# A change to a kernel

A Trainium2 kernel in Tile for eight cores. Each change is traced through the code before it is run; then its result is given, and at the end why.

## The inputs

From the reference program:

~~~python
D_MODEL = 1024
BATCH = 1
SEQ = 512
DEPTH = 2
GRID_W = 64
CTX_LEN = 256
HEAD_DIM = 64
N_Q_HEADS = 8
N_KV_HEADS = 2
GQA_GROUP = N_Q_HEADS // N_KV_HEADS
Q_W = N_Q_HEADS * HEAD_DIM
KV_W = N_KV_HEADS * HEAD_DIM
F_GROUPS = 8
F_GROUP_DIM = 64
F_W = F_GROUPS * F_GROUP_DIM
HYB_IN = Q_W + 2 * KV_W + F_W
HYB_OUT = Q_W + F_W
ROPE_HALF = HEAD_DIM // 2
ROPE_THETA = 10000.0
Q_BLOCK = 128
CONV_DIM = D_MODEL
CONV_WIDTH = 31
FFN_DIM = 2816
FFN_CONV_WIDTH = 3
N_EVEN = (DEPTH + 1) // 2
N_ODD = DEPTH // 2
NORM_EPS = 1e-6
LN_EPS = 1e-5
kernel_name = "hybrid_fourier_gqa_conformer_dit"
_drawn_inputs = setup_float32
def setup_float32(seed: int = 0) -> dict:
    key = jax.random.key(0)
    ks = jax.random.split(key, 32)
    D = D_MODEL
    nrm = lambda k, shape, s: jax.random.normal(k, shape, jnp.float32) * s
    return {
        "x": nrm(ks[0], (BATCH, SEQ, D), 1.0),
        "c": nrm(ks[1], (BATCH, D), 1.0),
        "ctx": nrm(ks[2], (BATCH, CTX_LEN, D), 1.0),
        "c_ctx": nrm(ks[3], (D,), 1.0),
        "w_ada": nrm(ks[4], (DEPTH, D, 6 * D), D ** -0.5),
        "b_ada": nrm(ks[5], (DEPTH, 6 * D), 0.02),
        "g_mix": 1.0 + nrm(ks[6], (DEPTH, D), 0.02),
        "g_ffn": 1.0 + nrm(ks[7], (DEPTH, D), 0.02),
        "w_in_hyb": nrm(ks[8], (N_EVEN, D, HYB_IN), D ** -0.5),
        "q_gain": 1.0 + nrm(ks[9], (N_EVEN, HEAD_DIM), 0.02),
        "k_gain": 1.0 + nrm(ks[10], (N_EVEN, HEAD_DIM), 0.02),
        "w_out_hyb": nrm(ks[11], (N_EVEN, HYB_OUT, D), HYB_OUT ** -0.5),
        "w_pw1": nrm(ks[12], (N_ODD, D, 2 * CONV_DIM), D ** -0.5),
        "b_pw1": nrm(ks[13], (N_ODD, 2 * CONV_DIM), 0.02),
        "w_cdw": nrm(ks[14], (N_ODD, CONV_WIDTH, CONV_DIM), CONV_WIDTH ** -0.5),
        "b_cdw": nrm(ks[15], (N_ODD, CONV_DIM), 0.02),
        "ln_g": 1.0 + nrm(ks[16], (N_ODD, CONV_DIM), 0.02),
        "ln_b": nrm(ks[17], (N_ODD, CONV_DIM), 0.02),
        "w_pw2": nrm(ks[18], (N_ODD, CONV_DIM, D), CONV_DIM ** -0.5),
        "b_pw2": nrm(ks[19], (N_ODD, D), 0.02),
        "w_up": nrm(ks[20], (DEPTH, D, 2 * FFN_DIM), D ** -0.5),
        "w_fdw": nrm(ks[21], (DEPTH, FFN_CONV_WIDTH, 2 * FFN_DIM), FFN_CONV_WIDTH ** -0.5),
        "b_fdw": nrm(ks[22], (DEPTH, 2 * FFN_DIM), 0.02),
        "w_down": nrm(ks[23], (DEPTH, FFN_DIM, D), FFN_DIM ** -0.5),
    }
def setup_float32(seed=0):
    import zlib
    import numpy as np
    out = dict(_drawn_inputs(seed))
    spreads = {}
    factors = {'ctx': 3.195,
     'g_mix': 5.769,
     'g_ffn': 2.938,
     'q_gain': 8.0,
     'k_gain': 8.0,
     'b_pw1': 25.416,
     'b_cdw': 24.659,
     'ln_g': 43.594,
     'ln_b': 45.8,
     'b_pw2': 28.682,
     'b_fdw': 3.673}
    for name, (base, spread) in spreads.items():
        noise = np.random.default_rng([zlib.crc32(name.encode()), seed]).standard_normal(out[name].shape)
        drawn = base * np.exp(spread * noise) if base else spread * noise
        out[name] = __import__('jax').numpy.asarray(drawn.astype(out[name].dtype))
    for name, factor in factors.items():
        out[name] = (out[name] * factor).astype(out[name].dtype)
    return out
def setup_inputs():
    return {k: jnp.asarray(v).astype(jnp.bfloat16) for k, v in setup_float32(0).items()}
~~~

## The kernel

This version passes the check below. Parts that the changes do not touch are left out, as marked.

~~~python
import contextlib
import math
import numpy as np
import ml_dtypes
from concourse import mybir, bass
F32 = mybir.dt.float32
F32R = mybir.dt.float32r
BF = mybir.dt.bfloat16
ACT = mybir.ActivationFunctionType
ALU = mybir.AluOpType
AX = mybir.AxisListType
ENG = mybir.EngineType
G = [list(range(8))]
CN = [(0, 1), (1, 3), (3, 5), (5, 8)]
CR = [(0, 2), (2, 4), (4, 6), (6, 7), (7, 8)]
def input_shard_spec():
    return {}
def _rope_tables():
    inv = 1.0 / (10000.0 ** (np.arange(0, 32, 2, dtype=np.float32) / 32))
    inv = np.concatenate([inv, inv])
    row = inv[:, None] * np.arange(8, dtype=np.float32)[None]
    col = inv[:, None] * np.arange(64, dtype=np.float32)[None]
    t = np.concatenate([np.tile(row, (4, 1)), np.tile(col, (4, 1))], 1)
    return np.concatenate([np.cos(t), np.sin(t)], 1).astype(np.float32)
def _rot_t():
    r = np.zeros((128, 128), np.float32)
    for h in range(4):
        b = 32 * h
        for m in range(16):
            r[b + m, b + m + 16] = -1.0
            r[b + 16 + m, b + m] = 1.0
    return np.ascontiguousarray(r.T)
def kernel(tc, ins, outs):
# ... lines 34 to 47 left out
    def gate_on(inst, on):
        tc.add_manual_dep(inst.ins, on.ins.name, mybir.DependencyInfo(mybir.DependencyClass.Sync, mybir.DependencyReason.DATA), reason="gate")
        return inst
    with contextlib.ExitStack() as stack:
# ... lines 52 to 55 left out
        def T(shape, dt, name, tag=None):
            return pool.tile(shape, dt, name=name, tag=tag or name)
        def TA(shape, dt, name, tag=None):
            return pool_a.tile(shape, dt, name=name, tag=tag or name)
        va1 = TA([32, 128], BF, "va1")
        vr = TA([96, 128], BF, "vr")
        vb = TA([96, 128], BF, "vb")
        vc = TA([16, 352], BF, "vc")
        xo = TA([96, 1024], BF, "xo")
        cst = T([128, 576], BF, "cst")
        ident = cst[:, 0:128]
        dft64 = cst[:, 128:256]
        i2t = cst[:, 384:448]
        rotc = cst[:, 448:576]
        tab = TA([128, 2, 72], F32, "tab")
        wa1 = TA([128, 8, 256], BF, "wa1")
        xn = TA([128, 6, 1024], BF, "xn")
        win = TA([128, 8, 256], BF, "win")
        rope = TA([128, 2, 8, 64], F32, "rope")
        fc = TA([128, 4, 1024], BF, "fc")
        wa2 = T([128, 8, 1280], BF, "wa2")
# ... lines 77 to 83 left out
        s.dma_start(out=xo[64:96, :], in_=ins["ctx"][0, bass.ds(pid * 32, 32), :])
        nc.sync.dma_start(out=cst[:], in_=bfc[:, :])
        nc.sync.dma_start(out=xn[:, 0:2], in_=xv[:, 0:2])
        s.preload_act_table_set("natural_log_exp_and_others")
        nc.sync.dma_start(out=xo[0:64, :], in_=ins["x"][0, bass.ds(pid * 64, 64), :])
        nc.sync.dma_start(out=wa1[:], in_=ins["w_ada"][0, :, bass.ds(pid * 256, 256)].rearrange("(k p) f -> p k f", p=128))
        nc.sync.dma_start(out=xn[:, 2:4], in_=xv[:, 2:4])
        nc.sync.dma_start(out=win[:, :, 0:64], in_=wiv[:, :, bass.ds(pid * 64, 64)])
        nc.sync.dma_start(out=win[:, :, 64:128], in_=wiv[:, :, bass.ds(kvh * 64 + 512, 64)])
        g.dma_start(out=va1[16:32, :], in_=ins["g_mix"][:, :].rearrange("i (b p) -> (i b) p", p=128))
        g.dma_start(out=tab[:].rearrange("p a b -> p (a b)"), in_=tabd[:, :])
        g.dma_start(out=vb[:], in_=ins["b_ada"][:, :].rearrange("i (b p) -> (i b) p", p=128))
        g.dma_start(out=vr[43:44, 0:64], in_=ins["q_gain"][:, :])
        g.dma_start(out=vr[43:44, 64:128], in_=ins["k_gain"][:, :])
        g.dma_start(out=vr[44:45, 0:64], in_=ins["k_gain"][:, :])
        for p0 in (0, 64):
            g.tensor_copy(out=rope[p0:p0 + 32], in_=tab[p0:p0 + 32, :, 0:8].unsqueeze(3).to_broadcast([32, 2, 8, 64]))
            g.tensor_copy(out=rope[p0 + 32:p0 + 64], in_=tab[p0 + 32:p0 + 64, :, 8:72].unsqueeze(2).to_broadcast([32, 2, 8, 64]))
        epst = T([128, 6], F32, "epst")
        v.memset(epst[:, 0:1], 1e-6)
        v.memset(epst[:, 1:2], 1e-5)
        v.memset(epst[:, 2:3], 0.0)
        v.memset(epst[0:64, 2:3], -math.log(8.0))
        v.memset(epst[:, 3:4], 0.0)
        onesb = T([128, 128], BF, "onesb")
        v.memset(onesb[:], 1.0)
        wrm = T([128, 512], BF, "wrm")
        v.memset(wrm[:], 0.0)
        def warm(n, dst):
            for _ in range(n):
                pe.matmul(dst[:], lhsT=onesb[:], rhs=wrm[:], start=True, stop=True)
        meanb = T([128, 128], BF, "meanb")
        v.memset(meanb[:], 1.0 / 1024)
        m1s = TA([128, 6], F32, "m1s")
        v.memset(m1s[:], 0.0)
        onesr = T([64, 64], F32R, "onesr")
        v.tensor_copy(out=onesr[:], in_=onesb[0:64, 0:64])
        half = TA([64, 128], F32R, "half")
        v.tensor_scalar(out=half[:], in0=onesb[0:64, :], scalar1=0.5, scalar2=None, op0=ALU.mult)
        stc = TA([128, 8, 34], F32R, "stc")
        v.tensor_scalar(out=stc[:], in0=wrm[:, 0:272].rearrange("p (a b) -> p a b", a=8), scalar1=0.0, scalar2=None, op0=ALU.mult)
        idr = TA([128, 128], F32R, "idr")
        v.tensor_copy(out=idr[:], in_=ident)
        bor = TA([128, 128], F32R, "bor")
        v.tensor_copy(out=bor[:], in_=cst[:, 256:384])
        xt = TA([128, 8, 768], F32R, "xt")
        qk = TA([64, 512], F32R, "qk")
        kf = TA([64, 768], F32R, "kf")
        vt = TA([128, 6, 64], BF, "vt")
        cat = TA([128, 512], BF, "cat")
        vat = T([128, 128], F32, "vat")
        vbt = T([128, 96], F32, "vbt")
        vct = T([128, 3, 16], F32, "vct")
        ch = T([128, 8, 4], BF, "ch")
        epsf = TA([2, 128], F32, "epsf")
        v.memset(epsf[:], 32e-6)
        epsr = TA([2, 128], F32R, "epsr")
        v.tensor_copy(out=epsr[:], in_=epsf[:])
        fbf = TA([128, 512], BF, "fbf")
        fu = TA([128, 4, 128], BF, "fu")
        wup, wdn = [], []
        def load_up(i, T, halves):
            if len(wup) <= i:
                wup.append(T([128, 8, 704], BF, f"wu{i}"))
            uv = ins["w_up"][i].rearrange("(k p) f -> p k f", p=128)
            return [nc.sync.dma_start(out=wup[i][:, :, h * 352:h * 352 + 352], in_=uv[:, :, bass.ds(pid * 352 + h * 2816, 352)]) for h in halves]
        def load_down(i, T):
            wd = T([128, 3, 1024], BF, f"wd{i}")
            nc.sync.dma_start(out=wd[:, 0:2], in_=ins["w_down"][i, bass.ds(pid * 352, 256), :].rearrange("(k p) f -> p k f", p=128))
            nc.sync.dma_start(out=wd[0:96, 2], in_=ins["w_down"][i, bass.ds(pid * 352 + 256, 96), :])
            wdn.append(wd)
        with tc.psum_pool(name="psA", bufs=1) as pp:
            def P(tag, shape, dt=F32, bufs=1):
                return pp.tile(shape, dt, name=tag, tag=tag, bufs=bufs)
            def PG(name):
                return pp.tile([128, 512], F32, name=name, tag="g", bufs=2)
            def PW(name):
                return pp.tile([128, 1024], F32, name=name, tag="w", bufs=2)
            def xpose(t, eng):
                tp = P("tp", [128, 8, 128], BF, 2)
                for k in range(8):
                    pe.transpose(tp[:, k, :], xn[:, t, k * 128:(k + 1) * 128], ident)
                if eng is v:
                    v.tensor_copy(out=xt[:, :, t * 128:(t + 1) * 128], in_=tp[:])
                else:
                    s.activation(xt[:, :, t * 128:(t + 1) * 128], tp[:], ACT.Copy)
            wps = PW("warm")[:, 0:512]
            pva = P("tp", [128, 1024], BF, 2)
            warm(5, wps)
            pe.transpose(pva[:, 0:32], va1[:], cst[0:32, 0:32])
            cs = TA([128, 16], F32, "cs")
            s.activation(cs[:], pva[:, 0:16], ACT.Exp, scale=-1.0)
            v.tensor_scalar(out=cs[:], in0=cs[:], scalar1=1.0, scalar2=None, op0=ALU.add)
            v.reciprocal(out=cs[:], in_=cs[:])
            v.tensor_tensor(out=cs[:], in0=cs[:], in1=pva[:, 0:16], op=ALU.mult)
# ... lines 179 to 182 left out
            v.tensor_copy(out=vat[:, 0:32], in_=pva[:, 0:32])
            warm(2, wps)
            sqj = TA([96, 1024], BF, "sqj")
            ssq = TA([96, 2], F32, "ssq")
            s.activation(sqj[:], xo[:], ACT.Square, accum_out=ssq[:, 0:1])
            s.activation(ssq[:, 1:2], ssq[:, 0:1], ACT.Ln, bias=epst[0:96, 0:1], scale=1.0 / 1024)
            s.activation(m1s[0:96, 4:5], ssq[:, 1:2], ACT.Exp, scale=-0.5)
            s.activation(m1s[0:96, 5:6], ssq[:, 1:2], ACT.Exp, scale=0.5)
            xpose(0, v)
            xpose(1, s)
            pvb = P("tp", [128, 1024], BF, 2)
            pe.transpose(pvb[:, 0:96], vb[:], cst[0:96, 0:96])
            v.tensor_copy(out=vbt[:], in_=pvb[:, 0:96])
            pa1 = PG("pa1")
            pa1v = pa1[:, 0:8].rearrange("p (b c) -> p b c", c=4)
            for b in range(2):
                for k in range(8):
                    pe.matmul(pa1v[:, b, :], lhsT=wa1[:, k, b * 128:b * 128 + 128], rhs=ch[:, k, :], start=(k == 0), stop=(k == 7))
            ada = v.tensor_reduce(out=m1s[:, 0:4], in_=pa1[:, 0:8].rearrange("p (b h) -> p b h", h=2), axis=AX.X, op=ALU.add)
            m1 = TA([128, 8, 6], F32, "m1")
            with tc.collective(replica_groups=G, shared_outs=[m1[:]], sems=1) as cc:
                (recv,) = cc.sems
                inc = cc.remote_dma_broadcast_einops(m1[:], m1s[:], remote_sem=recv, repeat="R p f -> S p R f")
                cc.wait_inc(recv, inc, acquire=[m1[:]])
            m1_sent = cc.last_trigger
            gate_on(nc.sync.dma_start(out=xn[:, 4:6], in_=ins["ctx"][0].rearrange("(t p) d -> p t d", p=128)), ada)
            nc.sync.dma_start(out=win[:, :, 128:192], in_=wiv[:, :, bass.ds(kvh * 64 + 640, 64)])
            nc.sync.dma_start(out=win[:, :, 192:256], in_=wiv[:, :, bass.ds(pid * 64 + 768, 64)])
            nc.sync.dma_start(out=wa2[:, :, 0:512], in_=ins["w_ada"][0, :, bass.ds(pid * 512 + 2048, 512)].rearrange("(k p) f -> p k f", p=128))
            nc.sync.dma_start(out=fc[:], in_=fcs[:, :].rearrange("(t p) f -> p t f", p=128))
# ... lines 213 to 228 left out
                nc.sync.dma_start(out=vc[h * 8:h * 8 + 6, :], in_=ins["w_fdw"][:, :, bass.ds(pid * 352 + h * 2816, 352)].rearrange("i t f -> (i t) f"))
                nc.sync.dma_start(out=vc[h * 8 + 6:h * 8 + 8, :], in_=ins["b_fdw"][:, bass.ds(pid * 352 + h * 2816, 352)])
            load_up(0, T, (0,))
            cosT = rope[:, 0].rearrange("p a b -> p (a b)")
            sinT = rope[:, 1].rearrange("p a b -> p (a b)")
            pvr = P("tp", [128, 1024], BF, 2)
            pe.transpose(pvr[:, 0:96], vr[:], cst[0:96, 0:96])
            gcol = TA([128, 2], F32, "gcol")
            v.tensor_copy(out=gcol[:], in_=pvr[:, 43:45])
            rgt = TA([128, 128], F32R, "rgt")
            v.tensor_scalar(out=rgt[:], in0=rotc, scalar1=gcol[:, 0:1], scalar2=None, op0=ALU.mult)
            xpose(2, s)
            xpose(3, v)
            ab = TA([128, 2, 16], F32, "ab")
            v.tensor_tensor(out=ab[:], in0=m1[:, :, 0:4].rearrange("p r (b c) -> p c r b", c=2), in1=vbt[:, 0:16].rearrange("p (r b) -> p r b", b=2).unsqueeze(1).to_broadcast([128, 2, 8, 2]), op=ALU.add)
            amul = TA([128, 2, 8], F32, "amul")
            v.scalar_tensor_tensor(out=amul[:], in0=ab[:, :, 8:16], scalar=1.0, in1=vat[:, 16:24].unsqueeze(1).to_broadcast([128, 2, 8]), op0=ALU.add, op1=ALU.mult)
            v.tensor_copy(out=stc[:, :, 0:2], in_=m1[:, :, 5:6].to_broadcast([128, 8, 2]))
            v.tensor_copy(out=stc[:, :, 32:34], in_=m1[:, :, 4:5].to_broadcast([128, 8, 2]))
            shl = TA([128, 2, 8, 2], BF, "shl")
            v.tensor_copy(out=shl[:, :, :, 0], in_=ab[:, :, 0:8])
            v.tensor_tensor(out=shl[:, :, :, 1], in0=ab[:, :, 0:8], in1=shl[:, :, :, 0], op=ALU.subtract)
            wqk = TA([128, 8, 128], F32R, "wqk")
            wvf = TA([128, 8, 128], F32R, "wvf")
            wcf = TA([128, 8, 128], F32R, "wcf")
            for k in range(8):
                if k % 3 == 2:
                    s.activation(wqk[:, k, :], win[:, k, 0:128], ACT.Copy, scale=amul[:, 0, k:k + 1])
                else:
                    v.tensor_scalar(out=wqk[:, k, :], in0=win[:, k, 0:128], scalar1=amul[:, 0, k:k + 1], scalar2=None, op0=ALU.mult)
            pst = PW("pst")
            for r in range(8):
                pe.matmul(pst[0:34, r * 64:r * 64 + 64], lhsT=stc[0:96, r, :], rhs=idr[0:96, 0:64], start=True, stop=True)
            for r in range(8):
                pe.matmul(pst[0:34, 512 + r * 32:544 + r * 32], lhsT=stc[0:96, r, :], rhs=idr[0:96, 64:96], start=True, stop=True)
            srow = TA([2, 768], F32R, "srow")
            s.activation(srow[:], pst[0:2, 0:768], ACT.Copy)
            s2row = TA([2, 768], F32R, "s2row")
            s.activation(s2row[:], pst[0:2, 0:768], ACT.Square)
            irow = TA([64, 768], F32R, "irow")
            s.activation(irow[32:34, :], pst[32:34, 0:768], ACT.Copy)
            brow = TA([2, 384], F32R, "brow")
            pb = PG("pb")
            for k in range(8):
                pe.matmul(pb[0:2, 0:128], lhsT=shl[:, 0, k, :], rhs=win[:, k, 0:128], start=(k == 0), stop=(k == 7))
            v.tensor_copy(out=brow[:, 0:128], in_=pb[0:2, 0:128])
            pq = PW("pq")
            pqk, prot = pq[:, 0:512], pq[:, 512:1024]
            for k in range(8):
                pe.matmul(pqk, lhsT=wqk[:, k, :], rhs=xt[:, k, 0:512], start=(k == 0), stop=False)
            pe.matmul(pqk, lhsT=brow[:, 0:128], rhs=srow[:, 0:512], start=False, stop=True)
            xpose(4, s)
            xpose(5, s)
            for k in range(8):
                if k % 3 == 2:
                    s.activation(wcf[:, k, :], win[:, k, 64:192], ACT.Copy, scale=amul[:, 1, k:k + 1])
                else:
                    v.tensor_scalar(out=wcf[:, k, :], in0=win[:, k, 64:192], scalar1=amul[:, 1, k:k + 1], scalar2=None, op0=ALU.mult)
            for k in range(8):
                if k in (2, 5):
                    s.activation(wvf[:, k, :], win[:, k, 128:256], ACT.Copy, scale=amul[:, 0, k:k + 1])
                else:
                    g.tensor_scalar(out=wvf[:, k, :], in0=win[:, k, 128:256], scalar1=amul[:, 0, k:k + 1], scalar2=None, op0=ALU.mult)
            pbc = PG("pbc")
            for k in range(8):
                pe.matmul(pbc[0:2, 0:128], lhsT=shl[:, 1, k, :], rhs=win[:, k, 64:192], start=(k == 0), stop=(k == 7))
            qs = TA([128, 512], F32R, "qs")
            s.activation(qs[:], pqk, ACT.Copy)
            sqq = TA([128, 512], F32R, "sqq")
            s.activation(sqq[:], qs[:], ACT.Square)
            t1 = TA([128, 512], F32, "t1")
            v.tensor_copy(out=brow[:, 128:256], in_=pbc[0:2, 0:128])
            v.scalar_tensor_tensor(out=t1[:], in0=qs[:], scalar=gcol[:, 0:1], in1=cosT, op0=ALU.mult, op1=ALU.mult)
            pk = PW("pk")
            pkc, pss = pk[:, 0:512], pk[:, 512:1024]
            for k in range(8):
                pe.matmul(pkc[:, 0:256], lhsT=wcf[:, k, :], rhs=xt[:, k, 512:768], start=(k == 0), stop=False)
            pe.matmul(pkc[:, 0:256], lhsT=brow[:, 128:256], rhs=srow[:, 512:768], start=False, stop=True)
            pe.matmul(prot, lhsT=rgt[:], rhs=qs[:], start=True, stop=True)
            pe.matmul(pss, lhsT=epsr[:], rhs=s2row[:, 0:512], start=True, stop=False)
            pe.matmul(pss, lhsT=bor[:], rhs=sqq[:], start=False, stop=True)
            kcx = TA([128, 256], F32, "kcx")
            s.activation(kcx[:], pkc[:, 0:256], ACT.Copy)
            sqc = TA([64, 256], F32R, "sqc")
            s.activation(sqc[:], kcx[0:64, :], ACT.Square)
            rn = TA([128, 512], F32, "rn")
            s.activation(rn[:], pss, ACT.Ln, scale=1.0 / 64)
            s.activation(rn[:], rn[:], ACT.Exp, scale=-0.5, bias=epst[:, 2:3])
            t2 = TA([128, 512], F32, "t2")
            v.tensor_tensor(out=t2[:], in0=prot, in1=sinT, op=ALU.mult)
            v.tensor_tensor(out=t1[:], in0=t1[:], in1=t2[:], op=ALU.add)
            pe.matmul(pkc[0:64, 256:512], lhsT=epsr[:, 0:64], rhs=s2row[:, 512:768], start=True, stop=False)
            pe.matmul(pkc[0:64, 256:512], lhsT=onesr[:], rhs=sqc[:], start=False, stop=True)
            rnc = TA([64, 256], F32, "rnc")
            s.activation(rnc[:], pkc[0:64, 256:512], ACT.Ln, scale=1.0 / 64)
            s.activation(rnc[:], rnc[:], ACT.Exp, scale=-0.5)
            for k in range(8):
                pe.matmul(pbc[0:2, 128:256], lhsT=shl[:, 0, k, :], rhs=win[:, k, 128:256], start=(k == 0), stop=(k == 7))
            prs = PW("prs")
            pe.matmul(prs[:, 0:512], lhsT=half[32:34, :], rhs=irow[32:34, 0:512], start=True, stop=True)
            pe.matmul(prs[:, 512:768], lhsT=half[32:34, :], rhs=irow[32:34, 512:768], start=True, stop=True)
            v.tensor_tensor(out=kf[:, 0:512], in0=t1[64:128, :], in1=rn[64:128, :], op=ALU.mult)
            v.tensor_tensor(out=qk[:, 0:256], in0=t1[0:64, 0:256], in1=rn[0:64, 0:256], op=ALU.mult)
            v.scalar_tensor_tensor(out=kf[:, 512:768], in0=kcx[0:64, :], scalar=gcol[0:64, 1:2], in1=rnc[:], op0=ALU.mult, op1=ALU.mult)
            rst = TA([128, 768], F32, "rst")
            s.activation(rst[:], prs[:, 0:768], ACT.Copy)
            v.tensor_copy(out=brow[:, 256:384], in_=pbc[0:2, 128:256])
            vcx = TA([64, 256], BF, "vcx")
            sps, ps, tps, ptts, sts = {}, {}, {}, {}, {}
            def scores(t):
                sp = sps[t] = PW("S")
                pe.matmul(sp[:, 0:512], lhsT=qk[:, t * 128:(t + 1) * 128], rhs=kf[:, 0:512], start=True, stop=True)
                pe.matmul(sp[:, 512:768], lhsT=qk[:, t * 128:(t + 1) * 128], rhs=kf[:, 512:768], start=True, stop=True)
            def rowmax(t):
                st = sts[t] = pool_a.tile([128, 4], F32, name="st", tag="st", bufs=4)
                v.reduce_max(out=st[:, 0:1], in_=sps[t][:, 0:768], axis=AX.X, negate=True)
            def expo(t):
                p = ps[t] = pool_a.tile([128, 768], BF, name="p", tag="p", bufs=4)
                s.activation(p[:], sps[t][:, 0:768], ACT.Exp, bias=sts[t][:, 0:1], accum_out=sts[t][:, 2:3])
            def norm(t):
                st = sts[t]
                v.reciprocal(out=st[:, 3:4], in_=st[:, 2:3])
                v.tensor_scalar(out=ps[t][:], in0=ps[t][:], scalar1=st[:, 3:4], scalar2=None, op0=ALU.mult)
            def ptrans(t):
                tp = tps[t] = P("tp", [128, 6, 128], BF, 2)
                for k in range(6):
                    pe.transpose(tp[:, k, :], ps[t][:, k * 128:(k + 1) * 128], ident)
            def pevac(t, eng):
                ptt = ptts[t] = pool_a.tile([128, 6, 128], BF, name="ptt", tag="ptt", bufs=3)
                if eng is v:
                    v.tensor_copy(out=ptt[:], in_=tps[t][:])
                else:
                    s.activation(ptt[:], tps[t][:], ACT.Copy)
            def values(t, po):
                for k in range(6):
                    pe.matmul(po[0:64, t * 128:(t + 1) * 128], lhsT=vt[:, k, :], rhs=ptts[t][:, k, :], start=(k == 0), stop=(k == 5))
            def fourier(tts):
                for tt in tts:
                    pe.matmul(py[64:128, :], lhsT=fu[:, tt, 0:64], rhs=fc[:, tt, 0:512], start=(tt == 0), stop=False)
                    pe.matmul(py[64:128, :], lhsT=fu[:, tt, 64:128], rhs=fc[:, tt, 512:1024], start=False, stop=(tt == 3))
            pvf = PG("pvf")
            pfu = PG("pfu")
            pvt = P("tp", [128, 8, 128], BF, 2)
            scores(0); rowmax(0); expo(0)
            v.tensor_tensor(out=qk[:, 256:512], in0=t1[0:64, 256:512], in1=rn[0:64, 256:512], op=ALU.mult)
            scores(1); rowmax(1); expo(1)
            for k in range(8):
                pe.matmul(pvf[:], lhsT=wvf[:, k, :], rhs=xt[:, k, 0:512], start=(k == 0), stop=False)
            pe.matmul(pvf[:], lhsT=brow[:, 256:384], rhs=srow[:, 0:512], start=False, stop=True)
            v.tensor_tensor(out=vcx[:], in0=kcx[64:128, :], in1=rst[64:128, 512:768], op=ALU.mult)
            norm(0)
            v.tensor_tensor(out=fbf[:], in0=pvf[:], in1=rst[:, 0:512], op=ALU.mult)
            scores(2)
            ptrans(0)
            norm(1)
            rowmax(2)
            pevac(0, s)
            scores(3)
            for t in range(2):
                pe.transpose(pvt[:, 4 + t, 0:64], vcx[:, t * 128:(t + 1) * 128], cst[0:64, 0:64])
            for t in range(4):
                pe.transpose(pvt[:, t, 0:64], fbf[0:64, t * 128:(t + 1) * 128], cst[0:64, 0:64])
            v.tensor_copy(out=vt[:], in_=pvt[:, 0:6, 0:64])
            for tt in range(4):
                pe.matmul(pfu[:, tt * 128:tt * 128 + 128], lhsT=fbf[64:128, tt * 128:(tt + 1) * 128], rhs=dft64[64:128, :], start=True, stop=True)
            expo(2)
            s.activation(fu[:].rearrange("p t f -> p (t f)"), pfu[:], ACT.Copy)
            ptrans(1)
            po = PG("po")
            values(0, po)
            rowmax(3)
            pevac(1, v)
            expo(3)
            py = PG("py")
            fourier((0, 1))
            values(1, po)
            norm(2); ptrans(2)
            pevac(2, s)
            norm(3); ptrans(3)
            pevac(3, v)
            fourier((2, 3))
            values(2, po)
            s.activation(cat[64:128, :], py[64:128, :], ACT.Copy)
            po3 = PW("po3")
            values(3, po3)
            s.activation(cat[0:64, 0:384], po[0:64, 0:384], ACT.Copy)
            v.tensor_copy(out=cat[0:64, 384:512], in_=po3[0:64, 384:512])
        xc = T([128, 8, 64], F32, "xc0")
        g.tensor_copy(out=xc[:], in_=xt[:, :, bass.ds(pid * 64, 64)])
        catr = T([128, 8, 64], BF, "catr")
        with tc.collective(replica_groups=G, shared_outs=[catr[:]], sems=1, stream="b") as cc:
            (recv,) = cc.sems
            inc = cc.remote_dma_broadcast_einops(catr[:], cat[:].rearrange("p (s t) -> p s t", t=64), remote_sem=recv, rearrange="R p S f -> S p R f")
            cc.wait_inc(recv, inc, acquire=[catr[:]])
        with tc.psum_pool(name="psC", bufs=1) as pp:
            def P(tag, shape, dt=F32, bufs=1):
                return pp.tile(shape, dt, name=tag, tag=tag, bufs=bufs)
            def MM(name):
                return pp.tile([128, 512], F32, name=name, tag="mm", bufs=7)
            def ada2(blocks, pa2):
# ... lines 429 to 434 left out
                m2 = T([128, 8, nb], F32, f"m2{nb}")
                with tc.collective(replica_groups=G, shared_outs=[m2[:]], sems=1, stream="c") as cc:
                    (recv,) = cc.sems
                    inc = cc.remote_dma_broadcast_einops(m2[:], ms[:], remote_sem=recv, repeat="R p f -> S p R f")
# ... lines 439 to 441 left out
            pvs = P("mm", [128, 1024], BF, 7)
            pe.transpose(pvs[:, 0:96], vs[:], cst[0:96, 0:96])
            v.tensor_copy(out=vat[:, 32:128], in_=pvs[:, 0:96])
            pvc = P("mm", [128, 8, 128], BF, 7)
            for j in range(3):
                w = 128 if j < 2 else 96
                pe.transpose(pvc[0:w, j, 0:16], vc[:, j * 128:j * 128 + w], cst[0:16, 0:16])
            v.tensor_copy(out=vct[:, 0:2], in_=pvc[:, 0:2, 0:16])
            v.tensor_copy(out=vct[0:96, 2], in_=pvc[0:96, 2, 0:16])
            stack_a.close()
            pool_l = stack.enter_context(tc.sbuf_pool(name="sbl", bufs=1, reuse_waits="tile"))
            def TL(shape, dt, name, tag=None, bufs=None):
                if bufs:
                    return pool_l.tile(shape, dt, name=name, tag=tag or name, bufs=bufs)
                return pool_l.tile(shape, dt, name=name, tag=tag or name)
            wps = MM("warm")
            warm(2, wps)
            pwv = [MM("pwo") for _ in range(4)]
            for d in range(8):
# ... lines 461 to 466 left out
            mod0 = T([128, 8, 4], F32, "mod0")
            v.tensor_tensor(out=mod0[:], in0=m2[:], in1=vbt[:, 16:48].rearrange("p (r b) -> p r b", b=4), op=ALU.add)
            m0 = mod0[:].rearrange("p r b -> p (r b)")
            gate = {("mix", 0): m0[:, 0:8], ("ffn", 0): m0[:, 24:32]}
            amods = T([128, 3, 8], F32, "amods")
            v.scalar_tensor_tensor(out=amods[:, 0], in0=m0[:, 16:24], scalar=1.0, in1=vat[:, 32:40], op0=ALU.add, op1=ALU.mult)
            bmods = [m0[:, 8:16], None, None]
            def residual(dst, src, gt, add, pn):
                sqx = TL([128, 8, 64], BF, "sqx")
                wps = MM("warm")
                for c in range(4):
                    for d in (2 * c, 2 * c + 1):
                        v.scalar_tensor_tensor(out=dst[:, d, :], in0=src[c][:, (d % 2) * 64:(d % 2) * 64 + 64], scalar=gt[:, d:d + 1], in1=add[:, d, :], op0=ALU.mult, op1=ALU.add)
                    s.activation(sqx[:, 2 * c:2 * c + 2], dst[:, 2 * c:2 * c + 2], ACT.Square)
                    for d in (2 * c, 2 * c + 1):
                        pe.matmul(pn[:], lhsT=onesb[:], rhs=sqx[:, d, :], start=(d == 0), stop=(d == 7))
                    if c < 3:
                        warm(1, wps)
            def norm_send(x, idx, pn, table="silu_and_others", nwarm=10):
# ... lines 486 to 505 left out
                return [hgs[c][:, :, (k - b) * 64:(k - b) * 64 + 64] for c, (b, e) in enumerate(CN) for k in range(b, e)]
            def ffn(i, hv, mid=None, filler=None, extra_outs=[], tail=None):
                wu, wd = wup[i], wdn[i]
                wid = [128, 128, 96]
# ... lines 510 to 514 left out
                    def up(h, k):
                        return pe.matmul(pus[h][0:w, :], lhsT=wu[:, k, h * 352 + j * 128:h * 352 + j * 128 + w], rhs=hv[k], start=(k == 0), stop=(k == 7))
# ... lines 517 to 543 left out
                def down(d, js):
                    if d not in pds:
                        pds[d] = MM("pd")
                    for j in js:
                        w = wid[j]
                        pe.matmul(pds[d][:], lhsT=wd[0:w, j, d * 128:(d + 1) * 128], rhs=act[0:w, j, :], start=(j == 0), stop=(j == 2))
# ... lines 550 to 581 left out
            def mid0(first):
                gate_on(nc.sync.dma_start(out=wa2[:, :, 512:1280], in_=ins["w_ada"][1, :, bass.ds(pid * 768, 768)].rearrange("(k p) f -> p k f", p=128)), first)
                pv1 = ins["w_pw1"][0].rearrange("(k p) f -> p k f", p=128)
                nc.sync.dma_start(out=wp1[:, :, 0:128], in_=pv1[:, :, bass.ds(pid * 128, 128)])
                nc.sync.dma_start(out=wp1[:, :, 128:256], in_=pv1[:, :, bass.ds(pid * 128 + 1024, 128)])
                nc.sync.dma_start(out=wp2[:], in_=ins["w_pw2"][0].rearrange("(k p) f -> p k f", p=128))
            m2b = []
            def mid02():
                m2b.append(ada2([4, 5, 6, 7, 8, 9], P("sm", [128, 10, 2])))
# ... lines 591 to 604 left out
            def sumsq(c):
                for d in range(*CR[c]):
                    pe.matmul(pn[:], lhsT=onesb[:], rhs=sqx[:, d, :], start=(d == 0), stop=(d == 7))
# ... lines 608 to 699 left out
            def x3_tokens():
                for hf in range(2):
                    px = MM("px")
                    for dd in range(4):
                        for e in range(2):
                            pe.matmul(px[0:64, dd * 128:(dd + 1) * 128], lhsT=x3h[:, e, hf * 4 + dd, :], rhs=ident, start=(e == 0), stop=(e == 1))
                    s.activation(x3t[:, hf * 512:(hf + 1) * 512], px[0:64, :], ACT.Copy)
# ... lines 707 to 728 left out
~~~

## The check

Each version is built for the chip and then run in the instruction-level simulator with its race detector on. The run must end, and the outputs must be finite and agree with the reference within bounds. A version can fail by a data race, a semaphore race, a deadlock, NaN or inf, wrong values, a read of memory that it has not written, or a refusal by the build. The simulator fills memory that was never written with NaN and refuses most reads of bytes that still belong to an earlier tile. Tile gives a tile its slot at its first write; tiles of one tag take their slots in the order in which the code first writes them, while other ready work may be reordered; a deadlock over slots is found when the kernel is built. The race detector takes semaphore waits and drains, with what follows from them, as order. Queue order serves between TensorE's matmuls and transposes, except in the row-tile case below; on another engine it does not order a compute instruction's write after an earlier compute instruction's read, whatever the distance. It also counts as data races, when nothing orders them, two engines on one PSUM bank and 32-partition quadrant, reads included; two matmuls from different row tiles of one tiling mode into one bank and quadrant; and two Pool instructions in which different Q7 cores both read or both write the same 16 partitions, the cores being counted from each operand's start partition. A wait on an engine's compute instruction covers its earlier compute instructions. Most reads of SBUF or PSUM bytes last written under another tensor's name are refused, padding included.

## Change 1, to the kernel above

~~~diff
--- before.py
+++ after.py
@@ -91,14 +91,11 @@
         nc.sync.dma_start(out=win[:, :, 0:64], in_=wiv[:, :, bass.ds(pid * 64, 64)])
         nc.sync.dma_start(out=win[:, :, 64:128], in_=wiv[:, :, bass.ds(kvh * 64 + 512, 64)])
         g.dma_start(out=va1[16:32, :], in_=ins["g_mix"][:, :].rearrange("i (b p) -> (i b) p", p=128))
+        g.dma_start(out=vb[:], in_=ins["b_ada"][:, :].rearrange("i (b p) -> (i b) p", p=128))
         g.dma_start(out=tab[:].rearrange("p a b -> p (a b)"), in_=tabd[:, :])
-        g.dma_start(out=vb[:], in_=ins["b_ada"][:, :].rearrange("i (b p) -> (i b) p", p=128))
         g.dma_start(out=vr[43:44, 0:64], in_=ins["q_gain"][:, :])
         g.dma_start(out=vr[43:44, 64:128], in_=ins["k_gain"][:, :])
         g.dma_start(out=vr[44:45, 0:64], in_=ins["k_gain"][:, :])
-        for p0 in (0, 64):
-            g.tensor_copy(out=rope[p0:p0 + 32], in_=tab[p0:p0 + 32, :, 0:8].unsqueeze(3).to_broadcast([32, 2, 8, 64]))
-            g.tensor_copy(out=rope[p0 + 32:p0 + 64], in_=tab[p0 + 32:p0 + 64, :, 8:72].unsqueeze(2).to_broadcast([32, 2, 8, 64]))
         epst = T([128, 6], F32, "epst")
         v.memset(epst[:, 0:1], 1e-6)
         v.memset(epst[:, 1:2], 1e-5)
@@ -118,10 +115,7 @@
         v.memset(m1s[:], 0.0)
         onesr = T([64, 64], F32R, "onesr")
         v.tensor_copy(out=onesr[:], in_=onesb[0:64, 0:64])
-        half = TA([64, 128], F32R, "half")
-        v.tensor_scalar(out=half[:], in0=onesb[0:64, :], scalar1=0.5, scalar2=None, op0=ALU.mult)
-        stc = TA([128, 8, 34], F32R, "stc")
-        v.tensor_scalar(out=stc[:], in0=wrm[:, 0:272].rearrange("p (a b) -> p a b", a=8), scalar1=0.0, scalar2=None, op0=ALU.mult)
+        stc = TA([128, 8, 2], F32R, "stc")
         idr = TA([128, 128], F32R, "idr")
         v.tensor_copy(out=idr[:], in_=ident)
         bor = TA([128, 128], F32R, "bor")
@@ -159,14 +153,17 @@
                 return pp.tile([128, 512], F32, name=name, tag="g", bufs=2)
             def PW(name):
                 return pp.tile([128, 1024], F32, name=name, tag="w", bufs=2)
+            xps = {}
+            def xevac(t, eng):
+                if eng is v:
+                    v.tensor_copy(out=xt[:, :, t * 128:(t + 1) * 128], in_=xps[t][:])
+                elif eng is s:
+                    s.activation(xt[:, :, t * 128:(t + 1) * 128], xps[t][:], ACT.Copy)
             def xpose(t, eng):
-                tp = P("tp", [128, 8, 128], BF, 2)
+                tp = xps[t] = P("tp", [128, 8, 128], BF, 2)
                 for k in range(8):
                     pe.transpose(tp[:, k, :], xn[:, t, k * 128:(k + 1) * 128], ident)
-                if eng is v:
-                    v.tensor_copy(out=xt[:, :, t * 128:(t + 1) * 128], in_=tp[:])
-                else:
-                    s.activation(xt[:, :, t * 128:(t + 1) * 128], tp[:], ACT.Copy)
+                xevac(t, eng)
             wps = PW("warm")[:, 0:512]
             pva = P("tp", [128, 1024], BF, 2)
             warm(5, wps)
@@ -190,9 +187,7 @@
             s.activation(m1s[0:96, 5:6], ssq[:, 1:2], ACT.Exp, scale=0.5)
             xpose(0, v)
             xpose(1, s)
-            pvb = P("tp", [128, 1024], BF, 2)
-            pe.transpose(pvb[:, 0:96], vb[:], cst[0:96, 0:96])
-            v.tensor_copy(out=vbt[:], in_=pvb[:, 0:96])
+            warm(1, wps)
             pa1 = PG("pa1")
             pa1v = pa1[:, 0:8].rearrange("p (b c) -> p b c", c=4)
             for b in range(2):
@@ -229,25 +224,36 @@
                 nc.sync.dma_start(out=vc[h * 8:h * 8 + 6, :], in_=ins["w_fdw"][:, :, bass.ds(pid * 352 + h * 2816, 352)].rearrange("i t f -> (i t) f"))
                 nc.sync.dma_start(out=vc[h * 8 + 6:h * 8 + 8, :], in_=ins["b_fdw"][:, bass.ds(pid * 352 + h * 2816, 352)])
             load_up(0, T, (0,))
+            with tc.issue_after(m1_sent.ins):
+                for p0 in (0, 64):
+                    g.tensor_copy(out=rope[p0:p0 + 32], in_=tab[p0:p0 + 32, :, 0:8].unsqueeze(3).to_broadcast([32, 2, 8, 64]))
+                    g.tensor_copy(out=rope[p0 + 32:p0 + 64], in_=tab[p0 + 32:p0 + 64, :, 8:72].unsqueeze(2).to_broadcast([32, 2, 8, 64]))
             cosT = rope[:, 0].rearrange("p a b -> p (a b)")
             sinT = rope[:, 1].rearrange("p a b -> p (a b)")
+            xpose(2, s)
+            xpose(3, v)
+            pvb = P("tp", [128, 1024], BF, 2)
+            pe.transpose(pvb[:, 0:96], vb[:], cst[0:96, 0:96])
+            v.tensor_copy(out=vbt[:], in_=pvb[:, 0:96])
             pvr = P("tp", [128, 1024], BF, 2)
             pe.transpose(pvr[:, 0:96], vr[:], cst[0:96, 0:96])
             gcol = TA([128, 2], F32, "gcol")
             v.tensor_copy(out=gcol[:], in_=pvr[:, 43:45])
             rgt = TA([128, 128], F32R, "rgt")
             v.tensor_scalar(out=rgt[:], in0=rotc, scalar1=gcol[:, 0:1], scalar2=None, op0=ALU.mult)
-            xpose(2, s)
-            xpose(3, v)
             ab = TA([128, 2, 16], F32, "ab")
             v.tensor_tensor(out=ab[:], in0=m1[:, :, 0:4].rearrange("p r (b c) -> p c r b", c=2), in1=vbt[:, 0:16].rearrange("p (r b) -> p r b", b=2).unsqueeze(1).to_broadcast([128, 2, 8, 2]), op=ALU.add)
             amul = TA([128, 2, 8], F32, "amul")
             v.scalar_tensor_tensor(out=amul[:], in0=ab[:, :, 8:16], scalar=1.0, in1=vat[:, 16:24].unsqueeze(1).to_broadcast([128, 2, 8]), op0=ALU.add, op1=ALU.mult)
-            v.tensor_copy(out=stc[:, :, 0:2], in_=m1[:, :, 5:6].to_broadcast([128, 8, 2]))
-            v.tensor_copy(out=stc[:, :, 32:34], in_=m1[:, :, 4:5].to_broadcast([128, 8, 2]))
+            v.tensor_copy(out=stc[:], in_=m1[:, :, 5:6].to_broadcast([128, 8, 2]))
             shl = TA([128, 2, 8, 2], BF, "shl")
             v.tensor_copy(out=shl[:, :, :, 0], in_=ab[:, :, 0:8])
             v.tensor_tensor(out=shl[:, :, :, 1], in0=ab[:, :, 0:8], in1=shl[:, :, :, 0], op=ALU.subtract)
+            rcol = TA([128, 6], F32, "rcol")
+            for p0 in (0, 64):
+                g.tensor_copy(out=rcol[p0:p0 + 64, 0:4], in_=m1[0:64, p0 // 64:8:2, 4])
+            for q_ in range(4):
+                g.tensor_copy(out=rcol[32 * q_:32 * q_ + 32, 4:6], in_=m1[64:96, q_:8:4, 4])
             wqk = TA([128, 8, 128], F32R, "wqk")
             wvf = TA([128, 8, 128], F32R, "wvf")
             wcf = TA([128, 8, 128], F32R, "wcf")
@@ -258,15 +264,13 @@
                     v.tensor_scalar(out=wqk[:, k, :], in0=win[:, k, 0:128], scalar1=amul[:, 0, k:k + 1], scalar2=None, op0=ALU.mult)
             pst = PW("pst")
             for r in range(8):
-                pe.matmul(pst[0:34, r * 64:r * 64 + 64], lhsT=stc[0:96, r, :], rhs=idr[0:96, 0:64], start=True, stop=True)
+                pe.matmul(pst[0:2, r * 64:r * 64 + 64], lhsT=stc[0:96, r, :], rhs=idr[0:96, 0:64], start=True, stop=True)
             for r in range(8):
-                pe.matmul(pst[0:34, 512 + r * 32:544 + r * 32], lhsT=stc[0:96, r, :], rhs=idr[0:96, 64:96], start=True, stop=True)
+                pe.matmul(pst[0:2, 512 + r * 32:544 + r * 32], lhsT=stc[0:96, r, :], rhs=idr[0:96, 64:96], start=True, stop=True)
             srow = TA([2, 768], F32R, "srow")
             s.activation(srow[:], pst[0:2, 0:768], ACT.Copy)
             s2row = TA([2, 768], F32R, "s2row")
             s.activation(s2row[:], pst[0:2, 0:768], ACT.Square)
-            irow = TA([64, 768], F32R, "irow")
-            s.activation(irow[32:34, :], pst[32:34, 0:768], ACT.Copy)
             brow = TA([2, 384], F32R, "brow")
             pb = PG("pb")
             for k in range(8):
@@ -277,18 +281,15 @@
             for k in range(8):
                 pe.matmul(pqk, lhsT=wqk[:, k, :], rhs=xt[:, k, 0:512], start=(k == 0), stop=False)
             pe.matmul(pqk, lhsT=brow[:, 0:128], rhs=srow[:, 0:512], start=False, stop=True)
-            xpose(4, s)
-            xpose(5, s)
             for k in range(8):
-                if k % 3 == 2:
+                if k in (2, 5):
                     s.activation(wcf[:, k, :], win[:, k, 64:192], ACT.Copy, scale=amul[:, 1, k:k + 1])
                 else:
                     v.tensor_scalar(out=wcf[:, k, :], in0=win[:, k, 64:192], scalar1=amul[:, 1, k:k + 1], scalar2=None, op0=ALU.mult)
-            for k in range(8):
-                if k in (2, 5):
-                    s.activation(wvf[:, k, :], win[:, k, 128:256], ACT.Copy, scale=amul[:, 0, k:k + 1])
-                else:
-                    g.tensor_scalar(out=wvf[:, k, :], in0=win[:, k, 128:256], scalar1=amul[:, 0, k:k + 1], scalar2=None, op0=ALU.mult)
+            for k in range(4):
+                g.tensor_scalar(out=wvf[:, k, :], in0=win[:, k, 128:256], scalar1=amul[:, 0, k:k + 1], scalar2=None, op0=ALU.mult)
+            xpose(4, None)
+            xpose(5, None)
             pbc = PG("pbc")
             for k in range(8):
                 pe.matmul(pbc[0:2, 0:128], lhsT=shl[:, 1, k, :], rhs=win[:, k, 64:192], start=(k == 0), stop=(k == 7))
@@ -296,44 +297,52 @@
             s.activation(qs[:], pqk, ACT.Copy)
             sqq = TA([128, 512], F32R, "sqq")
             s.activation(sqq[:], qs[:], ACT.Square)
+            xevac(4, s)
             t1 = TA([128, 512], F32, "t1")
+            v.scalar_tensor_tensor(out=t1[:], in0=qs[:], scalar=gcol[:, 0:1], in1=cosT, op0=ALU.mult, op1=ALU.mult)
+            xevac(5, v)
             v.tensor_copy(out=brow[:, 128:256], in_=pbc[0:2, 0:128])
-            v.scalar_tensor_tensor(out=t1[:], in0=qs[:], scalar=gcol[:, 0:1], in1=cosT, op0=ALU.mult, op1=ALU.mult)
             pk = PW("pk")
             pkc, pss = pk[:, 0:512], pk[:, 512:1024]
+            pe.matmul(prot, lhsT=rgt[:], rhs=qs[:], start=True, stop=True)
+            pe.matmul(pss, lhsT=epsr[:], rhs=s2row[:, 0:512], start=True, stop=False)
+            pe.matmul(pss, lhsT=bor[:], rhs=sqq[:], start=False, stop=True)
+            for k in range(8):
+                pe.matmul(pbc[0:2, 128:256], lhsT=shl[:, 0, k, :], rhs=win[:, k, 128:256], start=(k == 0), stop=(k == 7))
             for k in range(8):
                 pe.matmul(pkc[:, 0:256], lhsT=wcf[:, k, :], rhs=xt[:, k, 512:768], start=(k == 0), stop=False)
             pe.matmul(pkc[:, 0:256], lhsT=brow[:, 128:256], rhs=srow[:, 512:768], start=False, stop=True)
-            pe.matmul(prot, lhsT=rgt[:], rhs=qs[:], start=True, stop=True)
-            pe.matmul(pss, lhsT=epsr[:], rhs=s2row[:, 0:512], start=True, stop=False)
-            pe.matmul(pss, lhsT=bor[:], rhs=sqq[:], start=False, stop=True)
-            kcx = TA([128, 256], F32, "kcx")
-            s.activation(kcx[:], pkc[:, 0:256], ACT.Copy)
-            sqc = TA([64, 256], F32R, "sqc")
-            s.activation(sqc[:], kcx[0:64, :], ACT.Square)
             rn = TA([128, 512], F32, "rn")
             s.activation(rn[:], pss, ACT.Ln, scale=1.0 / 64)
             s.activation(rn[:], rn[:], ACT.Exp, scale=-0.5, bias=epst[:, 2:3])
+            kcx = TA([128, 256], BF, "kcx")
+            kcf = TA([64, 256], F32, "kcf")
+            s.activation(kcf[:], pkc[0:64, 0:256], ACT.Copy)
+            sqc = TA([64, 256], F32R, "sqc")
+            s.activation(sqc[:], kcf[:], ACT.Square)
             t2 = TA([128, 512], F32, "t2")
             v.tensor_tensor(out=t2[:], in0=prot, in1=sinT, op=ALU.mult)
             v.tensor_tensor(out=t1[:], in0=t1[:], in1=t2[:], op=ALU.add)
+            v.tensor_copy(out=brow[:, 256:384], in_=pbc[0:2, 128:256])
+            for k in (4, 5):
+                v.tensor_scalar(out=wvf[:, k, :], in0=win[:, k, 128:256], scalar1=amul[:, 0, k:k + 1], scalar2=None, op0=ALU.mult)
+            v.tensor_tensor(out=kf[:, 0:512], in0=t1[64:128, :], in1=rn[64:128, :], op=ALU.mult)
+            v.tensor_tensor(out=qk[:, 0:256], in0=t1[0:64, 0:256], in1=rn[0:64, 0:256], op=ALU.mult)
+            pvf = PG("pvf")
+            def vf(ks):
+                for k in ks:
+                    pe.matmul(pvf[:], lhsT=wvf[:, k, :], rhs=xt[:, k, 0:512], start=(k == 0), stop=False)
+            vf((0, 1, 2))
             pe.matmul(pkc[0:64, 256:512], lhsT=epsr[:, 0:64], rhs=s2row[:, 512:768], start=True, stop=False)
             pe.matmul(pkc[0:64, 256:512], lhsT=onesr[:], rhs=sqc[:], start=False, stop=True)
             rnc = TA([64, 256], F32, "rnc")
             s.activation(rnc[:], pkc[0:64, 256:512], ACT.Ln, scale=1.0 / 64)
             s.activation(rnc[:], rnc[:], ACT.Exp, scale=-0.5)
-            for k in range(8):
-                pe.matmul(pbc[0:2, 128:256], lhsT=shl[:, 0, k, :], rhs=win[:, k, 128:256], start=(k == 0), stop=(k == 7))
-            prs = PW("prs")
-            pe.matmul(prs[:, 0:512], lhsT=half[32:34, :], rhs=irow[32:34, 0:512], start=True, stop=True)
-            pe.matmul(prs[:, 512:768], lhsT=half[32:34, :], rhs=irow[32:34, 512:768], start=True, stop=True)
-            v.tensor_tensor(out=kf[:, 0:512], in0=t1[64:128, :], in1=rn[64:128, :], op=ALU.mult)
-            v.tensor_tensor(out=qk[:, 0:256], in0=t1[0:64, 0:256], in1=rn[0:64, 0:256], op=ALU.mult)
-            v.scalar_tensor_tensor(out=kf[:, 512:768], in0=kcx[0:64, :], scalar=gcol[0:64, 1:2], in1=rnc[:], op0=ALU.mult, op1=ALU.mult)
-            rst = TA([128, 768], F32, "rst")
-            s.activation(rst[:], prs[:, 0:768], ACT.Copy)
-            v.tensor_copy(out=brow[:, 256:384], in_=pbc[0:2, 128:256])
-            vcx = TA([64, 256], BF, "vcx")
+            for k in (6, 7):
+                s.activation(wvf[:, k, :], win[:, k, 128:256], ACT.Copy, scale=amul[:, 0, k:k + 1])
+            s.activation(kcx[64:128, :], pkc[64:128, 0:256], ACT.Copy)
+            vf((3, 4, 5))
+            v.scalar_tensor_tensor(out=kf[:, 512:768], in0=kcf[:], scalar=gcol[0:64, 1:2], in1=rnc[:], op0=ALU.mult, op1=ALU.mult)
             sps, ps, tps, ptts, sts = {}, {}, {}, {}, {}
             def scores(t):
                 sp = sps[t] = PW("S")
@@ -366,37 +375,36 @@
                 for tt in tts:
                     pe.matmul(py[64:128, :], lhsT=fu[:, tt, 0:64], rhs=fc[:, tt, 0:512], start=(tt == 0), stop=False)
                     pe.matmul(py[64:128, :], lhsT=fu[:, tt, 64:128], rhs=fc[:, tt, 512:1024], start=False, stop=(tt == 3))
-            pvf = PG("pvf")
+            scores(0)
+            vf((6, 7))
+            pe.matmul(pvf[:], lhsT=brow[:, 256:384], rhs=srow[:, 0:512], start=False, stop=True)
+            rowmax(0)
+            s.activation(fbf[:], pvf[:], ACT.Copy)
+            expo(0)
+            v.tensor_tensor(out=qk[:, 256:512], in0=t1[0:64, 256:512], in1=rn[0:64, 256:512], op=ALU.mult)
+            scores(1); rowmax(1); expo(1)
+            norm(0)
             pfu = PG("pfu")
             pvt = P("tp", [128, 8, 128], BF, 2)
-            scores(0); rowmax(0); expo(0)
-            v.tensor_tensor(out=qk[:, 256:512], in0=t1[0:64, 256:512], in1=rn[0:64, 256:512], op=ALU.mult)
-            scores(1); rowmax(1); expo(1)
-            for k in range(8):
-                pe.matmul(pvf[:], lhsT=wvf[:, k, :], rhs=xt[:, k, 0:512], start=(k == 0), stop=False)
-            pe.matmul(pvf[:], lhsT=brow[:, 256:384], rhs=srow[:, 0:512], start=False, stop=True)
-            v.tensor_tensor(out=vcx[:], in0=kcx[64:128, :], in1=rst[64:128, 512:768], op=ALU.mult)
-            norm(0)
-            v.tensor_tensor(out=fbf[:], in0=pvf[:], in1=rst[:, 0:512], op=ALU.mult)
+            for t in range(2):
+                pe.transpose(pvt[:, 4 + t, 0:64], kcx[64:128, t * 128:(t + 1) * 128], cst[64:128, 64:128])
+            for t in range(4):
+                pe.transpose(pvt[:, t, 0:64], fbf[0:64, t * 128:(t + 1) * 128], cst[0:64, 0:64])
+            for tt in range(4):
+                pe.matmul(pfu[:, tt * 128:tt * 128 + 128], lhsT=fbf[64:128, tt * 128:(tt + 1) * 128], rhs=dft64[64:128, :], start=True, stop=True)
+            v.tensor_tensor(out=vt[:], in0=pvt[:, 0:6, 0:64], in1=rcol[:].unsqueeze(2).to_broadcast([128, 6, 64]), op=ALU.mult)
             scores(2)
             ptrans(0)
+            rowmax(2)
             norm(1)
-            rowmax(2)
             pevac(0, s)
             scores(3)
-            for t in range(2):
-                pe.transpose(pvt[:, 4 + t, 0:64], vcx[:, t * 128:(t + 1) * 128], cst[0:64, 0:64])
-            for t in range(4):
-                pe.transpose(pvt[:, t, 0:64], fbf[0:64, t * 128:(t + 1) * 128], cst[0:64, 0:64])
-            v.tensor_copy(out=vt[:], in_=pvt[:, 0:6, 0:64])
-            for tt in range(4):
-                pe.matmul(pfu[:, tt * 128:tt * 128 + 128], lhsT=fbf[64:128, tt * 128:(tt + 1) * 128], rhs=dft64[64:128, :], start=True, stop=True)
             expo(2)
-            s.activation(fu[:].rearrange("p t f -> p (t f)"), pfu[:], ACT.Copy)
+            rowmax(3)
+            v.tensor_tensor(out=fu[:], in0=pfu[:].rearrange("p (t f) -> p t f", t=4), in1=rcol[:, 0:4].unsqueeze(2).to_broadcast([128, 4, 128]), op=ALU.mult)
             ptrans(1)
             po = PG("po")
             values(0, po)
-            rowmax(3)
             pevac(1, v)
             expo(3)
             py = PG("py")
~~~

### Trace

1. The hunks, in order.
   - `vb` DMA moves ahead of `tab`; the four Pool `rope` copies leave this spot.
   - `half` is dropped; `stc` shrinks to [128,8,2], so two memory-filling DVE ops go.
   - `xpose` splits off `xevac`, with a dict `xps` and an option of no evacuation.
   - The `pvb` transpose is replaced by `warm(1, wps)` and comes back after `xpose(3, v)`; tag "tp".
   - `rope` copies return under `tc.issue_after(m1_sent.ins)`; a new tile `rcol` [128,6] is filled by six Pool copies.
   - `pst` matmuls write 2 rows instead of 34; `irow` is dropped.
   - `wcf`/`wvf` production is split over ACT, DVE and Pool; `xpose(4, None)` and `xpose(5, None)` get later `xevac`.
   - `kcx` becomes bf16, with only rows 64:128 filled; `kcf` [64,256] is new; `prs`, `rst` and `vcx` are dropped; `pvf` accumulates in pieces through `vf`.
   - `fbf` becomes a plain ACT copy; the `pvt` transposes read `kcx[64:128]` and `fbf[0:64]`; `vt` and `fu` are scaled by `rcol` on evacuation.

2. Does `stc` still get every read byte written? `v.tensor_copy(out=stc[:], in_=m1[:, :, 5:6].to_broadcast([128, 8, 2]))` fills all 128x8x2. The matmuls read `stc[0:96, r, :]`, and `m1s` was zeroed in full before broadcast. `pst[0:2, ...]` covers columns 0:512 by r*64 and 512:768 by r*32, and `srow` and `s2row` read `pst[0:2, 0:768]` only. The removed rows 32:34 had readers only in `irow`, also removed. Closed.

3. Does `rcol` put the right reciprocal at each token? For t = 0, partition 0:64 takes r = 0 and partition 64:128 takes r = 1; for t = 3 they take 6 and 7. A core's `xo` holds 64 x tokens, so token 128t+p belongs to r = 2t + p//64: agreement. For context t = 4, partitions 32q take r = q; for t = 5, r = 4+q. A core holds 32 context tokens at rows 64:96, so r = 4(t-4)+p//32: agreement. Columns 0:4 are filled for [0:64] and [64:128], columns 4:6 for four blocks of 32. All 128x6 values are written before `vt` reads them.

4. Is the moved scaling the same arithmetic? `pvf` holds W·x + b·`srow`, with `srow` the Exp(+0.5 Ln) root. The transposed blocks multiplied by column 4 (Exp(-0.5 Ln)) give V per token. `fu` is `fbf` transposed through `dft64`, so a row factor per token after that matmul is equal. Context rows of `pkc[64:128]` follow the same form. Only rounding changes. Closed.

5. Pool cores: could the `rcol` copies collide? Counted from the operand start, `rcol[0:64, 0:4]` is written by cores 0..3, so partitions 32:64 belong to cores 2 and 3. `rcol[32:64, 4:6]` (q_=1) is written by cores 0 and 1. Different cores write the same 16-partition groups, columns 0:4 against 4:6. The bytes are disjoint, so no data dependency visibly asks for a wait between them; whether the builder adds one is not printed. The reads agree: `m1[0:64]` by cores 0..3 twice, `m1[64:96]` by cores 0 and 1 four times. The same question holds for `rope[32:64]` against the 128-partition `wvf` ops. A possible race, left open.

6. Tag "w", two slots: warm, pst, pq, pk, S0, S1, S2, S3, po3. `warm(1, wps)` is issued before `pst` is first written. S0 takes pq's slot, whose last readers are `qs` (ACT) and `t2` (DVE), both emitted earlier. S1 takes pk's, last read by `rnc` and the `kcx[64:128]` copy, both earlier. Tag "g": pa1, pb, pbc, pvf, pfu, po, py. `pvf` takes pb's slot (read by `brow[:, 0:128]`); `pfu` takes pbc's, last read by `brow[:, 256:384]`; `po` takes pvf's after `fbf`. Tag "tp": pva, x0, x1, x2, x3, pvb, pvr, x4, x5, pvt and the four `ptrans` tiles; `xevac(4, s)` and `xevac(5, v)` precede pvt. No cycle shows.

7. `wvf`: Pool writes k = 0..3, DVE 4 and 5, ACT 6 and 7; `vf((0,1,2))`, `vf((3,4,5))`, `vf((6,7))` read all eight in order, with `start` only at k = 0. Nothing else opens a group in `pvf`'s bank between the pieces. `brow[:, 256:384]` is written before the final matmul. Closed.

8. `pkc` is one bank. The `start=True` matmul on `pkc[0:64, 256:512]` clears bits in quadrants 0 and 1 after the 0:256 group has ended; the Trainium skill (PSUM) says bits are cleared, not data. The later ACT read of `pkc[64:128, 0:256]` is intact.

9. `kcx` is allocated [128,256], and rows 64:128 alone are written and read, so no unwritten read. What the new row position does in the PE is the next question. The lines are
   `pe.transpose(pvt[:, 4 + t, 0:64], kcx[64:128, t * 128:(t + 1) * 128], cst[64:128, 64:128])`
   and
   `pe.transpose(pvt[:, t, 0:64], fbf[0:64, t * 128:(t + 1) * 128], cst[0:64, 0:64])`.
   Each contracts 64 partitions. The first starts at SBUF partition 64, hence row tile 64; the second starts at 0, hence row tile 0. Both have 128 output partitions and 64 rows: the same tiling mode.

10. Do they share a bank and quadrant? `pvt` is [128, 8, 128] bf16: 8 x 128 x 2 = 2048 bytes, exactly one bank. Slots 4 and 5 start at bytes 1024 and 1280; slots 0..3 at 0, 256, 512, 768. All six writes cover partitions 0:128, so all four quadrants of that one bank. The byte ranges are disjoint, but the Trainium skill (PSUM) states that different row tiles may not access one bank at the same time and that software must synchronise them; disjoint columns do not help.

11. Is there a wait between the two loops? The `kcx` transposes wait for ACT's `kcx` copy and the slot. The `fbf` transposes wait for ACT's `fbf` copy, which depends on `pvf` matmuls emitted earlier, not on the `kcx` transposes. No instruction on another engine reads `pvt` between the loops; `vt` comes after both. No full-array matmul is written between them. Tile gives two TensorE instructions queue order only, which does not serve across row tiles. In the old code `vcx` sat at partitions 0:64, so both loops used row tile 0; the removed DVE multiply had moved it down from row 64.

12. Remaining: `pfu` reads `fbf[64:128]` with row tile 64 throughout, in its own bank. `vt` and `fu` each take one PSUM input plus SBUF `rcol`. Legal.

13. Ranking: the `pvt` row-tile conflict between `kcx[64:128]` and `fbf[0:64]` follows from the operands' partitions and is unordered on every schedule. The `rcol` core overlap is only possible and belongs to the same class. Values, slots and coverage otherwise hold. The forecast is a data race in the PSUM bank of `pvt`.

Verdict before the run: it fails with a data race (chance of passing: 5 in 100).

### Result

The version failed with a data race.

~~~text
concourse.bass_interp.WorkerRaceCondition: Worker process crashed during simulation: 1 (exit code 1), 2 (exit code 1), 3 (exit code 1), 4 (exit code 1), 5 (exit code 1), 6 (exit code 1), 7 (exit code 1), 8 (exit code 1)
Worker 1 raised bass_rust.PsumBankConflict: PSUM bank conflict (core 0): PE WRITE(tp_499) and the earlier PE WRITE(tp_499) both use PSUM bank 5, partitions 0-31, and nothing orders them: the earlier instruction is PE instruction #254 and engine PE is only synchronized with PE instructions through #248. PSUM collision: two Tensor Engine matmuls from different row tiles (stationary operands at SBUF partitions 64 and 0, tiling mode 64x128) write the same PSUM bank quadrant (partitions 0-127 and 0-127) without ordering. The PE array runs different row tiles of one tiling mode concurrently; on trn2 [cut]
Prior Instruction I-501 :  PE Matmult out=[dt.bfloat16@tp_499_set+640:[[1024, 128], [1, 64]]] in=[dt.bfloat16@cst_114_set+36928:[[576, 64], [1, 64]], dt.bfloat16@kcx_448_set+16512:[[256, 64], [1, 128]]] start_tensor_calc=True stop_tensor_calc=True is_transpose=True tile_size=(64, 128) tile_position=(64, 0) ldweights=False  layer=timed_kernel
Current Instruction I-502 :  PE Matmult out=[dt.bfloat16@tp_499_set:[[1024, 128], [1, 64]]] in=[dt.bfloat16@cst_114_set:[[576, 64], [1, 64]], dt.bfloat16@fbf_175_set:[[512, 64], [1, 128]]] start_tensor_calc=True stop_tensor_calc=True is_transpose=True tile_size=(64, 128) tile_position=(0, 0) ldweights=False  layer=timed_kernel
Prior Instruction Traceback:
File "kernel.py", line 390, in kernel
pe.transpose(pvt[:, 4 + t, 0:64], kcx[64:128, t * 128:(t + 1) * 128], cst[64:128, 64:128])
~~~

## Trying a fix

Steps 9 to 11 found it. I-501 is the `kcx[64:128]` transpose at row tile 64, I-502 the `fbf[0:64]` transpose at row tile 0; both write `pvt` (`tp_499`) in bank 5, with PE synchronized only through #248, before #254. The message is cut after "on trn2".

~~~diff
--- before.py
+++ after.py
@@ -386,12 +386,14 @@
             norm(0)
             pfu = PG("pfu")
+            pvx = P("tp", [128, 8, 128], BF, 2)
             pvt = P("tp", [128, 8, 128], BF, 2)
             for t in range(2):
-                pe.transpose(pvt[:, 4 + t, 0:64], kcx[64:128, t * 128:(t + 1) * 128], cst[64:128, 64:128])
+                pe.transpose(pvx[:, t, 0:64], kcx[64:128, t * 128:(t + 1) * 128], cst[64:128, 64:128])
             for t in range(4):
                 pe.transpose(pvt[:, t, 0:64], fbf[0:64, t * 128:(t + 1) * 128], cst[0:64, 0:64])
             for tt in range(4):
                 pe.matmul(pfu[:, tt * 128:tt * 128 + 128], lhsT=fbf[64:128, tt * 128:(tt + 1) * 128], rhs=dft64[64:128, :], start=True, stop=True)
-            v.tensor_tensor(out=vt[:], in0=pvt[:, 0:6, 0:64], in1=rcol[:].unsqueeze(2).to_broadcast([128, 6, 64]), op=ALU.mult)
+            v.tensor_tensor(out=vt[:, 4:6], in0=pvx[:, 0:2, 0:64], in1=rcol[:, 4:6].unsqueeze(2).to_broadcast([128, 2, 64]), op=ALU.mult)
+            v.tensor_tensor(out=vt[:, 0:4], in0=pvt[:, 0:4, 0:64], in1=rcol[:, 0:4].unsqueeze(2).to_broadcast([128, 4, 64]), op=ALU.mult)
             scores(2)
             ptrans(0)
~~~

`pvx` and `pvt` are live together in the two "tp" banks, so each row tile has its own bank, and no bank is added to the eight in use. They follow `xps[4]` and `xps[5]`, both evacuated earlier; `ptrans(0)` and `ptrans(1)` wait for the two `vt` products, which wait for nothing later. All of `vt` is written. The open Pool question about `rcol` remains, but those copies likely ran before I-502 without a report. Chance of passing: 83 in 100.

The patched version passed the check.

The run confirms that the check accepts one bank for each row tile; it settles nothing on a chip, where the patched version was not run. The patch cures the fault without a new wait between the two transpose loops. It gives up a free "tp" slot: `ptrans(0)` now waits for the `vt[:, 4:6]` product, which adds a DVE instruction.

## Why change 1 failed

The Trainium skill's PSUM page decides the case: different row tiles may not access one bank at the same time, and software must order them. TensorE queue order does not serve there, and disjoint bytes do not help. Before the change, the DVE multiply into `vcx` put the context values at partitions 0-63, so both loops ran on row tile 0. By the same page a chip is exposed to a collision error too.

The trace in hindsight. The forecast of the trace was right, and steps 9 to 11 decided it. The message confirms the mode, both positions and the missing order.

Step 5 left open whether the builder adds a wait. The `rcol` copies stand unchanged in the patched version, so its run reports no race there; the chip is not settled by it.

To carry over. When a change leaves the operands of a matmul or transpose at a different SBUF start partition, compare the row tile of every TensorE write into the same PSUM bank and quadrant. Disjoint columns and queue order do not separate different row tiles of one tiling mode; a wait between them or a bank for each does.
